# A change to a kernel

A Trainium2 kernel in Tile for eight cores. Each change is traced through the code before it is run; then its result is given, and at the end why.

## The inputs

From the reference program:

~~~python
D_MODEL = 2048
BATCH = 1
SEQ = 256
DEPTH = 1
N_HEADS = 8
HEAD_DIM = 128
ATTN_W = N_HEADS * HEAD_DIM
MOBA_BLOCK = 256
MOBA_TOPK = 3
Q_CHUNK = 64
POOL_WINDOWS = (2, 4, 8, 16)
POOL_GROUPS = len(POOL_WINDOWS)
POOL_W = 1024
POOL_GW = POOL_W // POOL_GROUPS
IN_W = 3 * ATTN_W + POOL_W
N_BRANCH = 2
D_FF = 5632
CONV_W = 3
ROPE_THETA = 10000.0
EPS = 1e-6
NEG = -1e30
kernel_name = "hybrid_moba_pool_convffn_block"
_drawn_inputs = setup_float32
def setup_float32(seed: int = 0) -> dict:
    key = jax.random.key(0)
    ks = jax.random.split(key, 20)
    nrm = lambda k, shape, s: jax.random.normal(k, shape, jnp.float32) * s
    L = DEPTH
    return {
        "x": nrm(ks[0], (BATCH, SEQ, D_MODEL), 1.0),
        "c": nrm(ks[1], (BATCH, D_MODEL), 1.0),
        "w_ada": nrm(ks[2], (L, D_MODEL, 6 * D_MODEL), 0.1 * D_MODEL ** -0.5),
        "b_ada": nrm(ks[3], (L, 6 * D_MODEL), 0.02),
        "norm_mix_g": 1.0 + nrm(ks[4], (L, D_MODEL), 0.02),
        "w_in": nrm(ks[5], (L, D_MODEL, IN_W), D_MODEL ** -0.5),
        "q_norm_g": 1.0 + nrm(ks[6], (L, HEAD_DIM), 0.02),
        "k_norm_g": 1.0 + nrm(ks[7], (L, HEAD_DIM), 0.02),
        "w_pool_grp": nrm(ks[8], (L, POOL_GROUPS, POOL_GW, POOL_GW), POOL_GW ** -0.5),
        "pool_scale": 1.0 + nrm(ks[9], (L, POOL_W), 0.02),
        "w_attn_br": nrm(ks[10], (L, ATTN_W, D_MODEL), ATTN_W ** -0.5),
        "w_pool_br": nrm(ks[11], (L, POOL_W, D_MODEL), POOL_W ** -0.5),
        "w_gate": nrm(ks[12], (L, D_MODEL, N_BRANCH * D_MODEL), D_MODEL ** -0.5),
        "b_gate": nrm(ks[13], (L, N_BRANCH * D_MODEL), 0.02),
        "w_o": nrm(ks[14], (L, D_MODEL, D_MODEL), D_MODEL ** -0.5),
        "norm_ffn_g": 1.0 + nrm(ks[15], (L, D_MODEL), 0.02),
        "w_up": nrm(ks[16], (L, D_MODEL, 2 * D_FF), D_MODEL ** -0.5),
        "conv_w": nrm(ks[17], (L, CONV_W, 2 * D_FF), CONV_W ** -0.5),
        "conv_b": nrm(ks[18], (L, 2 * D_FF), 0.02),
        "w_down": nrm(ks[19], (L, D_FF, D_MODEL), D_FF ** -0.5),
    }
def setup_float32(seed=0):
    import zlib
    import numpy as np
    out = dict(_drawn_inputs(seed))
    spreads = {}
    factors = {'b_ada': 3.54,
     'norm_mix_g': 8.0,
     'q_norm_g': 8.0,
     'k_norm_g': 8.0,
     'pool_scale': 28.126,
     'w_attn_br': 7.155,
     'w_gate': 4.617,
     'b_gate': 40.801,
     'norm_ffn_g': 24.214,
     'conv_b': 26.253}
    for name, (base, spread) in spreads.items():
        noise = np.random.default_rng([zlib.crc32(name.encode()), seed]).standard_normal(out[name].shape)
        drawn = base * np.exp(spread * noise) if base else spread * noise
        out[name] = __import__('jax').numpy.asarray(drawn.astype(out[name].dtype))
    for name, factor in factors.items():
        out[name] = (out[name] * factor).astype(out[name].dtype)
    return out
def setup_inputs():
    return {k: jnp.asarray(v).astype(jnp.bfloat16) for k, v in setup_float32(0).items()}
~~~

## The kernel

This version passes the check below.

~~~python
import numpy as np
import ml_dtypes
import concourse.bass as bass
from concourse.libnrt import PhysicalAddress
from concourse.replica_groups import get_dma_mask_from_physical, get_hbm_peer, logical_to_physical_core_id
from concourse import mybir
AX = ("core_a", "core_b", "hbm")
BF = mybir.dt.bfloat16
F32 = mybir.dt.float32
ACT = mybir.ActivationFunctionType
ALU = mybir.AluOpType
X = mybir.AxisListType.X
GROUPS = [list(range(8))]
EPS = 1e-6
D = 2048
def input_shard_spec():
    return {
        "w_in": (None, "hbm", None),
        "x": (None, None, AX),
        "norm_mix_g": (None, AX),
        "norm_ffn_g": (None, AX),
        "w_attn_br": (None, None, AX),
        "w_pool_br": (None, None, AX),
        "w_o": (None, None, AX),
        "w_down": (None, None, AX),
        "w_pool_grp": (None, ("core_a", "core_b"), None, "hbm"),
        "pool_scale": (None, AX),
    }
def _constants():
    s = np.arange(256)
    inv = 10000.0 ** (-np.arange(64, dtype=np.float32) / 64)
    ang = s.astype(np.float32)[:, None] * inv[None, :]
    rope = np.stack([np.cos(ang), np.sin(ang)], 1).astype(np.float32)
    rope = rope.reshape(2, 128, 2, 64).transpose(1, 0, 2, 3).reshape(128, 256)
    pools = []
    for w in (2, 4, 8, 16):
        m = np.zeros((128, 272), np.float32)
        for c in range(272):
            t, n = (c, w) if c < 256 else (c - 256, min(c - 255, w))
            m[max(0, t - w + 1):t + 1, c] = 1.0 / n
            if t < 128:
                m[t, c] -= 1.0
        pools.append(m)
    pools = np.stack(pools).astype(ml_dtypes.bfloat16)
    return np.ascontiguousarray(rope.astype(np.float16)), pools
def kernel(tc, ins, outs):
    nc = tc.nc
    PE, V, S, G, SP = nc.tensor, nc.vector, nc.scalar, nc.gpsimd, nc.sync
    rope_np, pool_np = _constants()
    rope_d = nc.inline_tensor(rope_np, name="rope_tab")
    pool_d = nc.inline_tensor(pool_np, name="pool_tab")
    pida = S.snap(S.partition_id())
    pidg = G.snap(G.partition_id())
    pidg2 = G.snap(pidg // 2)
    from contextlib import ExitStack
    with ExitStack() as es:
        wp = es.enter_context(tc.sbuf_pool(name="wp", bufs=1))
        cp = es.enter_context(tc.sbuf_pool(name="cp", bufs=1))
        gp = es.enter_context(tc.sbuf_pool(name="gp", bufs=1))
        tp = es.enter_context(tc.sbuf_pool(name="tp", bufs=3))
        ps = es.enter_context(tc.psum_pool(name="ps", bufs=1))
        es.enter_context(tc.manual_schedule())
        def bank(shape, dtype, name, tag="small"):
            return ps.tile(shape, dtype, name=name, tag=tag, bufs=4)
        def tmp(name, shape=(128, 256), dtype=F32):
            return tp.tile(list(shape), dtype, name=name, tag="t1k", bufs=13)
        stream = []
        window = 1000000
        def wait_for(d, earlier):
            tc.add_manual_dep(
                d.ins, earlier.ins.name,
                mybir.DependencyInfo(mybir.DependencyClass.Sync, mybir.DependencyReason.DATA),
                reason="order")
        def stream_dma(out, in_, window=window):
            d = SP.dma_start(out=out, in_=in_)
            size = int(np.prod(out.shape)) * 2
            cum = (stream[-1][1] if stream else 0) + size
            done = [i for i, c in stream if cum - c >= window]
            if done:
                tc.add_manual_dep(
                    d.ins, done[-1].ins.name,
                    mybir.DependencyInfo(mybir.DependencyClass.Sync, mybir.DependencyReason.DATA),
                    reason="pace")
            stream.append((d, cum))
            return d
        xrow = cp.tile([128, 2, 256], BF, name="xrow")
        S.dma_start(out=xrow[:], in_=ins["x"][0].rearrange("(t p) c -> p t c", p=128))
        va = cp.tile([30, 128], BF, name="va")
        S.dma_start(out=va[0:16, :], in_=ins["c"][0].rearrange("(k p) -> k p", p=128))
        wgrp = cp.tile([128, 2, 128], BF, name="wgrp")
        S.dma_start(out=wgrp[:], in_=ins["w_pool_grp"][0, 0].rearrange("(p k) d -> p k d", k=2))
        im = cp.tile([128, 256], BF, name="im")
        identb, maskb = im[:, 0:128], im[:, 128:256]
        G.memset(im[:], 0.0)
        G.affine_select(identb, identb, [[-1, 128]], ALU.not_equal, 1.0, 0, 1)
        G.affine_select(maskb, maskb, [[-1, 128]], ALU.is_ge, -1e30, 0, 1)
        bada = ins["b_ada"][0].rearrange("(f r j c) -> f r j c", f=6, r=8, j=2)
        for j in range(2):
            S.dma_start(out=va[16 + 6 * j:22 + 6 * j, :], in_=bada[:, bass.ds(pida, 1), j, :].rearrange("f r c -> (f r) c"))
        S.dma_start(out=va[28:30, :], in_=ins["norm_mix_g"][0].rearrange("(j c) -> j c", j=2))
        slots = dict(tag="w", bufs=11)
        ada = ins["w_ada"][0].rearrange("(k p) (f r c) -> p k f r c", p=128, f=6, r=8)
        win = ins["w_in"][0].rearrange("(k p) (f r c) -> p k f r c", p=128, f=4, r=4)
        wgt = ins["w_gate"][0].rearrange("(k p) (f r c) -> p k f r c", p=128, f=2, r=8)
        wup = ins["w_up"][0].rearrange("(k p) (f r c) -> p k f r c", p=128, f=2, r=8)
        def sl(v, k0, k1, f, who=None, c0=None, c1=None):
            return v[:, k0:k1, f, bass.ds(pid if who is None else who, 1), c0:c1].rearrange("p k r c -> p k (r c)")
        def wtile(name, shape):
            return wp.tile(shape, BF, name=name, **slots)
        ada1, w_in, w_u, w_gate, w_o, w_dn = [], [], [], [], [], []
        wpb = wp.tile([128, 8, 256], BF, name="wpb")
        wpbv = ins["w_pool_br"][0].rearrange("(k p) c -> p k c", p=128)
        stream_dma(wpb[:, 0:4, :], wpbv[:, 0:4, :])
        pid = SP.snap(SP.partition_id())
        pid2 = SP.snap(pid // 2)
        pidp = PE.snap(PE.partition_id())
        hb = PE.snap(pidp % 2)
        half4, own, oth = PE.snap(hb * 4), PE.snap(hb * 128), PE.snap(128 - hb * 128)
        for ch in range(4):
            t = wtile(f"ada1_{ch}", [128, 4, 2, 256])
            for f in range(2):
                stream_dma(t[:, :, f, :], sl(ada, 4 * ch, 4 * ch + 4, f))
            ada1.append(t)
        KORD = (0, 2, 4, 6, 1, 3, 5, 7)
        for ch in range(4):
            t = wtile(f"win_{ch}", [128, 2, 4, 256])
            for i in range(2):
                stream_dma(t[:, i, :, :], win[:, KORD[2 * ch + i], :, bass.ds(pid2, 1), :].rearrange("p f r c -> p f (r c)"))
            w_in.append(t)
        def load_halves(t, v, after=None, at=0):
            for q in range(2):
                d = stream_dma(t[:, 4 * q:4 * q + 4, :], v[:, 4 * q:4 * q + 4, :])
                if after is not None and q == at:
                    wait_for(d, after)
        def load_gate(f, h, qs, after=None):
            if qs[0] == 0:
                w_gate.append(wtile(f"wg_{f}{h}", [128, 8, 256]))
            for q in qs:
                d = stream_dma(w_gate[-1][:, 4 * q:4 * q + 4, :], sl(wgt, 8 * h + 4 * q, 8 * h + 4 * q + 4, f))
                if after is not None and q == qs[0]:
                    wait_for(d, after)
        load_gate(1, 0, (0, 1))
        load_gate(1, 1, (0,))
        wab = []
        ada2 = {}
        def load_ada2(f, h, after=None, at=0):
            t = wtile(f"ada2_{f}_{h}", [128, 8, 256])
            load_halves(t, sl(ada, 8 * h, 8 * h + 8, f), after, at)
            ada2.setdefault(f, []).append(t)
        def load_after_projection(after):
            load_gate(1, 1, (1,), after)
            for h in range(2):
                load_gate(0, h, (0, 1))
            stream_dma(wpb[:, 4:8, :], wpbv[:, 4:8, :])
            wab.append(wtile("wab", [128, 8, 256]))
            load_halves(wab[0], ins["w_attn_br"][0].rearrange("(k p) c -> p k c", p=128))
            for h in range(2):
                t = wtile(f"w_o{h}", [128, 8, 256])
                load_halves(t, ins["w_o"][0].rearrange("(k p) c -> p k c", p=128)[:, 8 * h:8 * h + 8, :])
                w_o.append(t)
            load_ada2(2, 0)
        r2b = [cp.tile([128, 258], F32, name=f"r2_{i}") for i in range(6)]
        identf = cp.tile([128, 128], F32, name="identf")
        V.tensor_copy(identf[:], identb)
        onesf = cp.tile([128, 128], F32, name="onesf")
        G.memset(onesf[:], 1.0)
        epsb = cp.tile([128, 1], F32, name="epsb")
        G.memset(epsb[:], EPS)
        mhalf = cp.tile([128, 4], F32, name="mhalf")
        G.memset(mhalf[:], -0.5)
        with tc.collective(replica_groups=GROUPS, sems=24, shared_outs=[]) as cc:
            sems = list(cc.sems)
            def exchange(dst, src, **pattern):
                sem = sems.pop(0)
                cc.shared_outs = [*cc.shared_outs, dst]
                n = cc.remote_dma_broadcast_einops(dst, src, remote_sem=sem, **pattern)
                cc.wait_inc(sem, n, acquire=[dst])
            def gather(dst, src):
                exchange(dst, src, repeat="R p f -> S p R f")
            def rstd_from(ssq, n, width, name):
                m = cp.tile([128, width], F32, name=name + "m")
                V.tensor_scalar(m[:], ssq, 1.0 / n, EPS, ALU.mult, ALU.add)
                r = cp.tile([128, width], F32, name=name)
                G.tensor_tensor(r[:], m[:], mhalf[:, 0:width], ALU.pow)
                return r
            xsq = tmp("xsq")
            ssx = cp.tile([128, 2], F32, name="ssx")
            for t in range(2):
                V.scalar_tensor_tensor(xsq[:], xrow[:, t, :], 1.0, xrow[:, t, :], ALU.mult, ALU.mult, accum_out=ssx[:, t:t + 1])
            ssxa = gp.tile([128, 8, 2], F32, name="ssxa")
            gather(ssxa[:], ssx[:])
            gqkr = cp.tile([1, 256], BF, name="gqkr")
            G.dma_start(out=gqkr[:, 0:128], in_=ins["q_norm_g"][:, :])
            G.dma_start(out=gqkr[:, 128:256], in_=ins["k_norm_g"][:, :])
            onesb = cp.tile([1, 128], BF, name="onesb")
            G.memset(onesb[:], 1.0)
            pt = bank([128, 30], BF, "pt")
            PE.transpose(pt[:], va[:], identb[0:30, 0:30])
            vaT = cp.tile([128, 30], F32, name="vaT")
            V.tensor_copy(vaT[:], pt[:])
            th = cp.tile([128, 16], F32, name="th")
            S.activation(th[:], vaT[:, 0:16], ACT.Tanh, scale=0.5)
            cs2 = cp.tile([128, 16], F32, name="cs2")
            V.scalar_tensor_tensor(cs2[:], th[:], 1.0, vaT[:, 0:16], ALU.add, ALU.mult)
            cs = cp.tile([128, 16], BF, name="cs")
            V.tensor_scalar(cs[:], cs2[:], 0.5, None, ALU.mult)
            ssxs = cp.tile([128, 2], F32, name="ssxs")
            V.tensor_reduce(ssxs[:], ssxa[:].rearrange("p r f -> p f r"), X, ALU.add)
            rx = rstd_from(ssxs[:], D, 2, "rx")
            xh = cp.tile([128, 2, 256], F32, name="xh", tag="c2k", bufs=6)
            for t in range(2):
                V.tensor_scalar(xh[:, t, :], xrow[:, t, :], rx[:, t:t + 1], None, ALU.mult)
            pm = bank([128, 16], F32, "pm")
            for k in range(12):
                for i in range(4):
                    f, j = divmod(i, 2)
                    PE.matmul(pm[:, i:i + 1], ada1[k // 4][:, k % 4, f, 128 * j:128 * j + 128], cs[:, k:k + 1],
                              start=(k == 0 and i == 0), stop=False, skip_group_check=True)
            phx = []
            for j in range(2):
                p = bank([128, 256], F32, "phx")
                for t in range(2):
                    PE.transpose(p[:, 128 * t:128 * t + 128], xh[:, t, 128 * j:128 * j + 128], identf[:])
                phx.append(p)
            for k in range(12, 16):
                for i in range(4):
                    f, j = divmod(i, 2)
                    PE.matmul(pm[:, i:i + 1], ada1[k // 4][:, k % 4, f, 128 * j:128 * j + 128], cs[:, k:k + 1],
                              start=False, stop=(k == 15), skip_group_check=True)
            mod = cp.tile([128, 6, 2], F32, name="mod")
            biasv = vaT[:, 16:28].rearrange("p (j f) -> p f j", j=2)
            V.tensor_tensor(mod[:, 0:2, :], pm[:, 0:4].rearrange("p (f j) -> p f j", j=2), biasv[:, 0:2, :], ALU.add)
            a1 = cp.tile([128, 2], F32, name="a1")
            V.scalar_tensor_tensor(a1[:], mod[:, 1, :], 1.0, vaT[:, 28:30], ALU.add, ALU.mult)
            def warm(n):
                p = bank([128, 256], F32, "warm", "acc")
                for _ in range(n):
                    PE.matmul(p[:], identb, im[:], start=True, stop=True)
            hT = []
            for j in range(2):
                hs = cp.tile([128, 256], BF, name=f"hs{j}")
                V.tensor_scalar(hs[:], phx[j][:], a1[:, j:j + 1], mod[:, 0, j:j + 1], ALU.mult, ALU.add)
                h = gp.tile([128, 8, 256], BF, name=f"hT{j}", tag=f"hT{j}", bufs=1)
                gather(h[:], hs[:])
                hT.append(h)
            gqk = bank([128, 2, 128], F32, "gqk")
            PE.matmul(gqk[:].rearrange("p q c -> p (q c)"), onesb[:], gqkr[:], start=True, stop=True)
            xT = cp.tile([128, 2, 256], F32, name="xT")
            pxt = bank([128, 2, 256], BF, "pxt")
            for j in range(2):
                for t in range(2):
                    PE.transpose(pxt[:, j, 128 * t:128 * t + 128], xrow[:, t, 128 * j:128 * j + 128], identb)
            S.copy(xT[:], pxt[:])
            warm(12)
            ropet = cp.tile([128, 2, 2, 64], mybir.dt.float16, name="ropet")
            G.dma_start(out=ropet[:], in_=rope_d[:, :].rearrange("p (t w c) -> p t w c", t=2, w=2))
            mpool = cp.tile([128, 272], BF, name="mpool")
            G.dma_start(out=mpool[:], in_=pool_d[bass.ds(pidg2, 1), :, :].rearrange("r p s -> p (r s)"))
            vb = cp.tile([7, 128], BF, name="vb")
            bg = ins["b_gate"][0].rearrange("(f r j c) -> f r j c", f=2, r=8, j=2)
            for j in range(2):
                G.dma_start(out=vb[2 * j:2 * j + 2, :], in_=bg[:, bass.ds(pidg, 1), j, :].rearrange("f r c -> (f r) c"))
            G.dma_start(out=vb[4:6, :], in_=ins["norm_ffn_g"][0].rearrange("(j c) -> j c", j=2))
            G.dma_start(out=vb[6:7, :], in_=ins["pool_scale"][:, :])
            def proj_psum(n, name, tag):
                return [bank([128, n], F32, f"{name}{t}", tag) for t in range(2)]
            p_oth, p_own, pu = proj_psum(384, "poth", "acc"), proj_psum(384, "pown", "acc"), proj_psum(256, "pu", "small")
            def proj(p, n, w3, i0, i1):
                for i in range(i0, i1):
                    R, j = divmod(KORD[i], 2)
                    for t in range(2):
                        lt = hT[j][:, bass.ds(half4 + R, 1), 128 * t:128 * t + 128].rearrange("p r s -> p (r s)")
                        PE.matmul(p[t][:].rearrange("p (f c) -> p f c", f=n), lt, w3(i), start=(i == 0), stop=(i == 7))
            def w_qkv(off):
                return lambda i: w_in[i // 2][:, i % 2, 0:3, bass.ds(off, 128)]
            for i0 in (0, 4):
                proj(p_oth, 3, w_qkv(oth), i0, i0 + 4)
                proj(p_own, 3, w_qkv(own), i0, i0 + 4)
            proj(pu, 1, lambda i: w_in[i // 2][:, i % 2, 3:4, :], 0, 8)
            def to_peer(dst, src):
                sem = sems.pop(0)
                cc.shared_outs = [*cc.shared_outs, dst]
                for arm in tc.SwitchCoreId([mybir.EngineType.Pool]):
                    nbr = get_hbm_peer(arm.pa)
                    cc.remote_dma(dst, src, remote_sem=sem, pid=nbr.peer_pid, routing_id=nbr.peer_routing_id,
                                  dma_engine_mask=nbr.peer_dma_mask)
                cc.wait_inc(sem, 16, acquire=[dst])
            sqk = cp.tile([128, 2, 256], F32, name="sqk", tag="c2k", bufs=6)
            S.copy(sqk[:, 0, :], p_oth[0][:, 0:256])
            sqkd = V.tensor_copy(sqk[:, 1, :], p_oth[1][:, 0:256])
            gqkp = gp.tile([128, 2, 256], F32, name="gqkp")
            to_peer(gqkp[:], sqk[:])
            load_after_projection(sqkd)
            CG = cp.tile([128, 2, 2, 128], F32, name="CG", tag="c2k", bufs=6)
            SG = cp.tile([128, 2, 2, 128], F32, name="SG", tag="c2k", bufs=6)
            for q in range(2):
                for hf in range(2):
                    a, b = slice(64 * hf, 64 * hf + 64), slice(64 - 64 * hf, 128 - 64 * hf)
                    V.tensor_tensor(CG[:, :, q, a], ropet[:, :, 0, :], gqk[:, q:q + 1, a].broadcast_to([128, 2, 64]), ALU.mult)
                    V.tensor_tensor(SG[:, :, q, a], ropet[:, :, 1, :], gqk[:, q:q + 1, b].broadcast_to([128, 2, 64]), ALU.mult)
            svu = cp.tile([128, 2, 384], BF, name="svu", tag="gt", bufs=2)
            for t in range(2):
                S.copy(svu[:, t, 0:128], p_oth[t][:, 256:384])
            ssq = cp.tile([128, 4], F32, name="ssq")
            vrow = cp.tile([128, 2, 128], BF, name="vrow")
            urow = cp.tile([128, 2, 256], BF, name="urow")
            qk = cp.tile([128, 2, 2, 128], F32, name="qk", tag="c2k", bufs=6)
            qraw = cp.tile([128, 2, 256], F32, name="qraw", tag="c2k", bufs=6)
            tab = cp.tile([128, 2], F32, name="tab")
            S.activation(tab[:, 0:1], epsb[:], ACT.Sqrt)
            vown = cp.tile([128, 2, 128], F32, name="vown")
            for t in range(2):
                S.copy(vown[:, t, :], p_own[t][:, 256:384])
            for t in range(2):
                V.tensor_tensor(qraw[:, t, :], p_own[t][:, 0:256], gqkp[:, t, :], ALU.add)
                for q in range(2):
                    S.activation(xsq[:, 0:128], qraw[:, t, 128 * q:128 * q + 128], ACT.Square, accum_out=ssq[:, 2 * t + q:2 * t + q + 1])
            rqkm = cp.tile([128, 4], F32, name="rqkm")
            S.activation(rqkm[:], ssq[:], ACT.Sqrt, bias=epsb[:], scale=1.0 / 128)
            for t in range(2):
                S.copy(svu[:, t, 128:384], pu[t][:])
            S.activation(tab[:, 1:2], epsb[:], ACT.Exp)
            for t in range(2):
                pq = qraw[:, t, :].rearrange("p (q h c) -> p q h c", q=2, h=2)
                ra = tmp("ra", (128, 2, 128))
                V.tensor_tensor(ra[:], qraw[:, t, :].rearrange("p (q c) -> p q c", q=2), CG[:, t, :, :], ALU.mult)
                rb = tmp("rb", (128, 2, 128))
                V.tensor_tensor(rb[:, :, 0:64], pq[:, :, 1, :], SG[:, t, :, 0:64], ALU.mult)
                V.tensor_tensor(rb[:, :, 64:128], pq[:, :, 0, :], SG[:, t, :, 64:128], ALU.mult)
                e = (G, V)[t]
                e.tensor_tensor(qk[:, t, :, 0:64], ra[:, :, 0:64], rb[:, :, 0:64], ALU.subtract)
                e.tensor_tensor(qk[:, t, :, 64:128], ra[:, :, 64:128], rb[:, :, 64:128], ALU.add)
            gvu = gp.tile([128, 2, 384], BF, name="gvu")
            to_peer(gvu[:], svu[:])
            vc = cp.tile([4, 2, 704], BF, name="vc")
            vcr = cp.tile([4, 2, 64], BF, name="vcr")
            cw = ins["conv_w"][0].rearrange("j (f r c) -> j f r c", f=2, r=8)
            cb = ins["conv_b"].rearrange("o (f r c) -> o f r c", f=2, r=8)
            for (v, c0, c1) in ((vc, 0, 704), (vcr, 0, 64)):
                G.dma_start(out=v[0:3, :, :], in_=cw[:, :, bass.ds(pidg, 1), c0:c1].rearrange("j f r c -> j f (r c)"))
                G.dma_start(out=v[3:4, :, :], in_=cb[:, :, bass.ds(pidg, 1), c0:c1].rearrange("o f r c -> o f (r c)"))
            rqk = cp.tile([128, 4], F32, name="rqk")
            V.reciprocal(rqk[:], rqkm[:])
            qs = cp.tile([128, 2], F32, name="qs")
            for t in (1, 0):
                V.tensor_scalar(qk[:, t, 1, :], qk[:, t, 1, :], rqk[:, 2 * t + 1:2 * t + 2], None, ALU.mult)
            for t in range(2):
                V.tensor_scalar(qs[:, t:t + 1], rqk[:, 2 * t:2 * t + 1], 128 ** -0.5, None, ALU.mult)
            pg = {}
            def gate(i, k0, k1):
                f, j = divmod(i, 2)
                if k0 == 0:
                    pg[i] = bank([128, 256], F32, "pg", "acc")
                for k in range(k0, k1):
                    R, jj = divmod(k, 2)
                    PE.matmul(pg[i][:], w_gate[2 * (1 - f) + k // 8][:, k % 8, 128 * j:128 * j + 128], hT[jj][:, R, :],
                              start=(k == 0), stop=(k == 15))
            gate(2, 0, 16)
            gate(3, 0, 2)
            pqk = bank([128, 2, 256], F32, "pqk")
            for q in range(2):
                for t in (1, 0):
                    PE.transpose(pqk[:, q, 128 * t:128 * t + 128], qk[:, t, q, :], identf[:])
            qkT = cp.tile([128, 2, 256], F32, name="qkT", tag="c2k", bufs=6)
            S.copy(qkT[:, 0, :], pqk[:, 0, :])
            V.tensor_copy(qkT[:, 1, :], pqk[:, 1, :])
            for t in range(2):
                V.tensor_tensor(urow[:, t, :], pu[t][:], gvu[:, t, 128:384], ALU.add)
            pvb = bank([128, 8], BF, "pvb")
            PE.transpose(pvb[:, 0:7], vb[:], identb[0:7, 0:7])
            vbT = cp.tile([128, 7], F32, name="vbT")
            S.copy(vbT[:], pvb[:, 0:7])
            hbg = cp.tile([128, 4], F32, name="hbg")
            S.mul(hbg[:], vbT[:, 0:4], 0.5)
            gate(3, 2, 12)
            pscr, prs = [], []
            for t in range(2):
                w = 128 * t + 128
                p = bank([128, 256], F32, "pscr")
                for kt in range(t + 1):
                    kb = slice(128 * kt, 128 * kt + 128)
                    PE.matmul(p[:, kb], qkT[:, 0, 128 * t:128 * t + 128], qkT[:, 1, kb], start=True, stop=(kt < t))
                PE.matmul(p[:, w - 128:w], identb, maskb, start=False, stop=True)
                pscr.append(p)
            pd = bank([128, 2, 256], F32, "pd")
            for h in range(2):
                u0, u1 = (urow[:, t, :].rearrange("p (c k) -> p k c", k=2)[:, h, :] for t in range(2))
                PE.matmul(pd[:, h, 0:16], u0, mpool[:, 256:272], start=True, stop=True)
                PE.matmul(pd[:, h, 16:128], u0, mpool[:, 16:128], start=True, stop=True)
                PE.matmul(pd[:, h, 128:256], u0, mpool[:, 128:256], start=True, stop=False)
                PE.matmul(pd[:, h, 128:256], u1, mpool[:, 0:128], start=False, stop=True)
            for t in range(2):
                w = 128 * t + 128
                mx = tp.tile([128, 1], F32, name="mx")
                V.tensor_reduce(mx[:], pscr[t][:, 0:w], X, ALU.max)
                nb = tp.tile([128, 1], F32, name="nb")
                V.tensor_scalar(nb[:], mx[:], qs[:, t:t + 1], -1.0, ALU.mult, ALU.mult)
                V.tensor_tensor(vrow[:, t, :], vown[:, t, :], gvu[:, t, 0:128], ALU.add)
                pr = tmp("pr")
                sm = tp.tile([128, 1], F32, name="sm")
                S.activation(pr[:, 0:w], pscr[t][:, 0:w], ACT.Exp, bias=nb[:], scale=qs[:, t:t + 1], accum_out=sm[:])
                prs.append((pr, sm))
            ds = cp.tile([128, 2, 256], BF, name="ds")
            S.copy(ds[:], pd[:])
            gt = [cp.tile([128, 2, 256], F32, name=f"gt{f}", tag="gt", bufs=2) for f in range(2)]
            def gate_tanh(i):
                f, j = divmod(i, 2)
                S.activation(gt[f][:, j, :], pg[i][:], ACT.Tanh, bias=hbg[:, 2 * j + f:2 * j + f + 1], scale=0.5)
            pmx = bank([128, 256], F32, "pmx")
            gate(3, 12, 16)
            gate(0, 0, 6)
            for kk in range(2):
                PE.matmul(pmx[:], wgrp[:, kk, :], ds[:, kk, :], start=(kk == 0), stop=(kk == 1))
            mxs = cp.tile([128, 256], BF, name="mxs")
            pbs = []
            for t in range(2):
                w = 128 * t + 128
                pr, sm = prs[t]
                rs = tp.tile([128, 1], F32, name="rs")
                V.reciprocal(rs[:], sm[:])
                pb = tmp("pb", (128, 256), BF)
                V.tensor_scalar(pb[:, 0:w], pr[:, 0:w], rs[:], None, ALU.mult)
                pbs.append(pb)
            V.tensor_scalar(mxs[:], pmx[:], vbT[:, 6:7], None, ALU.mult)
            mx8 = gp.tile([128, 8, 256], BF, name="mx8", tag="mx8", bufs=1)
            gather(mx8[:], mxs[:])
            gate_tanh(2)
            gate_tanh(3)
            gate(0, 6, 12)
            PT = cp.tile([128, 2, 256], BF, name="PT")
            ppt = bank([128, 2, 256], BF, "ppt")
            for t in range(2):
                for kt in range(t + 1):
                    PE.transpose(ppt[:, kt, 128 * t:128 * t + 128], pbs[t][:, 128 * kt:128 * kt + 128], identb)
            V.tensor_copy(PT[:, 0, :], ppt[:, 0, :])
            V.tensor_copy(PT[:, 1, 128:256], ppt[:, 1, 128:256])
            gate(0, 12, 16)
            gate(1, 0, 2)
            pav = bank([128, 256], F32, "pav")
            PE.matmul(pav[:, 0:128], vrow[:, 0, :], PT[:, 0, 0:128], start=True, stop=True)
            PE.matmul(pav[:, 128:256], vrow[:, 0, :], PT[:, 0, 128:256], start=True, stop=False)
            PE.matmul(pav[:, 128:256], vrow[:, 1, :], PT[:, 1, 128:256], start=False, stop=True)
            as_ = cp.tile([128, 256], BF, name="as_")
            asd = S.copy(as_[:], pav[:])
            aT = gp.tile([128, 8, 256], BF, name="aT", tag="aT", bufs=1)
            gather(aT[:], as_[:])
            load_ada2(2, 1, asd)
            for h in range(2):
                load_ada2(4, h)
            gate_tanh(0)
            gate(1, 2, 16)
            gate_tanh(1)
            m2s = []
            for j in range(2):
                pyp = bank([128, 256], F32, "pyp")
                for k in range(8):
                    PE.matmul(pyp[:], wpb[:, k, 128 * j:128 * j + 128], mx8[:, k, :], start=(k == 0), stop=(k == 7))
                m2 = tmp("m2")
                V.scalar_tensor_tensor(m2[:], gt[1][:, j, :], 1.0, pyp[:], ALU.add, ALU.mult)
                m2s.append(m2)
            mT = []
            for j in range(2):
                pya = bank([128, 256], F32, "pya")
                for k in range(8):
                    PE.matmul(pya[:], wab[0][:, k, 128 * j:128 * j + 128], aT[:, k, :], start=(k == 0), stop=(k == 7))
                m1 = tmp("m1")
                V.scalar_tensor_tensor(m1[:], gt[0][:, j, :], 1.0, pya[:], ALU.add, ALU.mult)
                ms = cp.tile([128, 256], BF, name=f"ms{j}")
                msd = V.tensor_tensor(ms[:], m1[:], m2s[j][:], ALU.add)
                m = gp.tile([128, 8, 256], BF, name=f"mT{j}", tag=f"mT{j}", bufs=1)
                gather(m[:], ms[:])
                mT.append(m)
            for h in range(2):
                load_ada2(3, h, msd if h == 0 else None)
            pvc = bank([128, 11, 4], F32, "pvc")
            for ti in range(11):
                lt = vc[:, ti // 5, 64 + 128 * (ti % 5):192 + 128 * (ti % 5)] if ti < 10 else vcr[:].rearrange("p f c -> p (f c)")
                PE.matmul(pvc[:, ti, :], lt, identb[0:4, 0:4], start=True, stop=True)
            cwT = cp.tile([128, 11, 4], F32, name="cwT")
            S.copy(cwT[:], pvc[:])
            nws = cp.tile([128, 11], F32, name="nws")
            V.tensor_tensor(nws[:], cwT[:, :, 2], cwT[:, :, 1], ALU.add)
            V.scalar_tensor_tensor(nws[:], nws[:], -1.0, cwT[:, :, 0], ALU.mult, ALU.subtract)
            pm2 = bank([128, 1, 2], F32, "pm2")
            pm3r = bank([128, 2, 2], F32, "pm3r")
            def mod2(f):
                for j in range(2):
                    for k in range(16):
                        PE.matmul((pm2 if f == 2 else pm3r)[:, 0 if f == 2 else f - 3, j:j + 1], ada2[f][k // 8][:, k % 8, 128 * j:128 * j + 128], cs[:, k:k + 1],
                                  start=(k == 0), stop=(k == 15))
            mod2(2)
            warm(9)
            mod2(4)
            po = [bank([128, 256], F32, "po", "acc") for _ in range(2)]
            for jj in range(2):
                for j in range(2):
                    for R in range(8):
                        k = 2 * R + jj
                        PE.matmul(po[j][:], w_o[k // 8][:, k % 8, 128 * j:128 * j + 128], mT[jj][:, R, :],
                                  start=(jj == 0 and R == 0), stop=(jj == 1 and R == 7))
            a2 = cp.tile([128, 2], F32, name="a2")
            V.tensor_tensor(mod[:, 4, :], pm3r[:, 1, :], biasv[:, 4, :], ALU.add)
            V.scalar_tensor_tensor(a2[:], mod[:, 4, :], 1.0, vbT[:, 4:6], ALU.add, ALU.mult)
            V.tensor_tensor(mod[:, 2, :], pm2[:, 0, :], biasv[:, 2, :], ALU.add)
            g1h = cp.tile([128, 2], F32, name="g1h")
            V.tensor_scalar(g1h[:], mod[:, 2, :], 0.5, None, ALU.mult)
            xs = [cp.tile([128, 256 + 4 * j], BF, name=f"xs{j}") for j in range(2)]
            xa = [gp.tile([128, 8, 258 + 2 * j], BF, name=f"xa{j}") for j in range(2)]
            xsd = []
            x1T = cp.tile([128, 2, 256], F32, name="x1T")
            sq1 = cp.tile([128, 2, 256], F32, name="sq1", tag="c2k", bufs=6)
            for j in range(2):
                V.scalar_tensor_tensor(x1T[:, j, :], po[j][:], g1h[:, j:j + 1], xT[:, j, :], ALU.mult, ALU.add)
                S.square(sq1[:, j, :], x1T[:, j, :])
                xsd.append(V.tensor_scalar(xs[j][:, 0:256], x1T[:, j, :], a2[:, j:j + 1], None, ALU.mult))
                if j == 0:
                    gather(xa[0][:, :, 0:256], xs[0][:])
            mod2(3)
            V.tensor_tensor(mod[:, 3, :], pm3r[:, 0, :], biasv[:, 3, :], ALU.add)
            for j in range(2):
                shd = V.tensor_copy(xs[1][:, 258 - 2 * j:260 - 2 * j], mod[:, 3, j:j + 1].broadcast_to([128, 2]))
            gather(xa[1][:], xs[1][:])
            V.tensor_copy(xa[0][:, :, 256:258], xa[1][:, :, 258:260])
            w_up0, w_up1 = [], []
            for (lst, c0, c1) in ((w_up0, 0, 320), (w_up1, 320, 704)):
                for ch in range(4):
                    t = wp.tile([128, 4, 2, c1 - c0], BF, name=f"wup{c0}_{ch}")
                    for f in range(2):
                        d = stream_dma(t[:, :, f, :], sl(wup, 4 * ch, 4 * ch + 4, f, None, c0, c1))
                        if c0 == 0 and ch == 1 and f == 0:
                            wait_for(d, shd)
                    lst.append(t)
            wdv = ins["w_down"][0].rearrange("(r q) c -> q r c", r=8)
            w_dr = wp.tile([128, 4, 256], BF, name="w_dr")
            def load_dn(c):
                t = wtile(f"wdn_{c}", [128, 8, 256])
                for q in range(2):
                    stream_dma(t[:, 4 * q:4 * q + 4, :], wdv[64 + 128 * c:192 + 128 * c, 4 * q:4 * q + 4, :], *((3000000,) if c == 4 else ()))
                w_dn.append(t)
            load_dn(0)
            load_dn(1)
            wdr = ins["w_down"][0].rearrange("(a b q) c -> b q a c", a=4, b=2)
            for b in range(2):
                stream_dma(w_dr[64 * b:64 * b + 64, :, :], wdr[b, 0:64, :, :])
            for h in range(2):
                load_ada2(5, h)
            for c in range(2, 5):
                load_dn(c)
            og = []
            for t in range(2):
                ogt = gp.tile([128, 8, 256], BF, name=f"og{t}")
                og.append(ogt)
            pss = bank([128, 2], F32, "pss")
            for t in range(2):
                for j in range(2):
                    PE.matmul(pss[:, t:t + 1], sq1[:, j, 128 * t:128 * t + 128], onesf[:, 0:1], start=(j == 0), stop=(j == 1))
            ss1 = cp.tile([128, 2], F32, name="ss1")
            S.copy(ss1[:], pss[:])
            ss1a = gp.tile([128, 8, 2], F32, name="ss1a")
            gather(ss1a[:], ss1[:])
            wl = cp.tile([128, 16, 2, 64], BF, name="wl", tag="wl", bufs=1)
            S.copy(wl[:, 0:4, :, :], w_up0[0][:, :, :, 0:64])
            V.tensor_copy(wl[:, 4:8, :, :], w_up0[1][:, :, :, 0:64])
            ss1s = cp.tile([128, 2], F32, name="ss1s")
            V.tensor_reduce(ss1s[:], ss1a[:].rearrange("p r f -> p f r"), X, ALU.add)
            r1 = rstd_from(ss1s[:], D, 2, "r1")
            px1 = bank([128, 2, 256], F32, "px1")
            for t in range(2):
                for j in range(2):
                    PE.transpose(px1[:, t, 128 * j:128 * j + 128], x1T[:, j, 128 * t:128 * t + 128], identf[:])
            warm(5)
            x1r = cp.tile([128, 2, 256], F32, name="x1r")
            S.copy(x1r[:], px1[:])
            dgs = []
            for t in range(2):
                dg = tmp("dg", (128, 128))
                V.tensor_scalar(dg[:], identf[:], r1[:, t:t + 1], None, ALU.mult)
                dgs.append(dg)
            for ch in range(2, 4):
                G.tensor_copy(wl[:, 4 * ch:4 * ch + 4, :, :], w_up0[ch][:, :, :, 0:64])
            pup = {}
            def lhs_up(ti, k):
                if ti == 10:
                    return wl[:, k, :, :].rearrange("p f c -> p (f c)")
                f, c = divmod(ti, 5)
                if c < 2:
                    return w_up0[k // 4][:, k % 4, f, 64 + 128 * c:192 + 128 * c]
                return w_up1[k // 4][:, k % 4, f, 128 * (c - 2):128 * (c - 2) + 128]
            def up_mm(ti, R, jj, first, last, n=258):
                PE.matmul(pup[ti][:, 0:n], lhs_up(ti, 2 * R + jj), xa[jj][:, R, 0:n], start=first, stop=last, skip_group_check=True)
            conv, pre = {}, {}
            def up_read(ti):
                p = pup[ti]
                r2 = r2b[len(pre) % 6]
                V.tensor_scalar(r2[:, 0:2], p[:, 256:258], -1.0, None, ALU.mult)
                V.tensor_tensor(r2[:, 2:258], p[:, 0:256], rb1[:], ALU.mult)
                kc = tp.tile([128, 1], F32, name="kc", bufs=8)
                V.scalar_tensor_tensor(kc[:], r2[:, 0:1], nws[:, ti:ti + 1], cwT[:, ti, 3:4], ALU.mult, ALU.add)
                c0 = tmp("c0")
                S.activation(c0[:], r2[:, 2:258], ACT.Identity, bias=kc[:], scale=cwT[:, ti, 2:3])
                pre[ti] = (r2, c0)
            mid = {}
            def up_conv_a(ti):
                r2, c0 = pre[ti]
                a1 = tmp("a1")
                S.activation(a1[:], r2[:, 1:257], ACT.Copy, scale=cwT[:, ti, 1:2])
                c1 = tmp("c1")
                G.tensor_tensor(c1[:], c0[:], a1[:], ALU.add)
                mid[ti] = c1
            def up_conv_b(ti):
                c2 = tmp("c2")
                V.scalar_tensor_tensor(c2[:], pre[ti][0][:, 0:256], cwT[:, ti, 0:1], mid[ti][:], ALU.mult, ALU.add)
                conv[ti] = c2
            def up_conv(ti):
                r2, c0 = pre[ti]
                c1 = tmp("c1")
                V.scalar_tensor_tensor(c1[:], r2[:, 1:257], cwT[:, ti, 1:2], c0[:], ALU.mult, ALU.add)
                c2 = tmp("c2")
                V.scalar_tensor_tensor(c2[:], r2[:, 0:256], cwT[:, ti, 0:1], c1[:], ALU.mult, ALU.add)
                conv[ti] = c2
            hid = {}
            tanhs = {}
            def glu_tanh(c):
                n = 128 if c < 5 else 64
                a = conv[c if c < 5 else 10][0:n, :]
                t = tmp("tg")
                S.activation(t[0:n, :], a, ACT.Tanh, scale=0.5)
                tanhs[c] = t
            ugs = {}
            def glu_u(c):
                n = 128 if c < 5 else 64
                a = conv[c if c < 5 else 10][0:n, :]
                u = tmp("ug")
                V.scalar_tensor_tensor(u[0:n, :], tanhs[c][0:n, :], 1.0, a, ALU.add, ALU.mult)
                ugs[c] = u
            def glu(c):
                n = 128 if c < 5 else 64
                if c < 5:
                    b = conv[5 + c][:]
                else:
                    cb2 = tmp("cb2", (64, 256))
                    V.tensor_copy(cb2[:], conv[10][64:128, :])
                    b = cb2[:]
                hs = cp.tile([n, 256], BF, name=f"hid{c}")
                V.tensor_tensor(hs[:], ugs[c][0:n, :], b, ALU.mult)
                hg = gp.tile([n, 8, 256], BF, name=f"hidg{c}", tag=("hT0", "hT1", "mx8", "aT", "mT0", "mT1")[c], bufs=1)
                if c == 4:
                    for t in range(2):
                        gather(hg[:, :, 128 * t:128 * t + 128], hs[:, 128 * t:128 * t + 128])
                else:
                    gather(hg[:], hs[:])
                hid[c] = hg
            group0 = [0, 5, 1, 6, 10]
            by_f = [0, 1, 5, 6, 10]
            for ti in by_f:
                pup[ti] = bank([128, 258], F32, "pup", "acc" if ti < 10 else "small")
                for R in range(2):
                    up_mm(ti, R, 0, R == 0, False, 256)
            for ti in by_f:
                for R in range(2):
                    PE.matmul(pup[ti][:, 256:258], lhs_up(ti, 2 * R), xa[1][:, R, 258:260], start=False, stop=False, skip_group_check=True)
                for R in range(2):
                    up_mm(ti, R, 1, False, False)
            for R0 in (2,):
                for ti in by_f:
                    for R in (R0, R0 + 1):
                        for jj in range(2):
                            up_mm(ti, R, jj, False, False)
            prb = bank([128, 256], F32, "prb")
            for t in range(2):
                PE.matmul(prb[:, 128 * t:128 * t + 128], onesf[:], dgs[t][:], start=True, stop=True)
            rb1 = cp.tile([128, 256], F32, name="rb1")
            S.copy(rb1[:], prb[:])
            for ti in group0:
                for R in range(4, 8):
                    for jj in range(2):
                        up_mm(ti, R, jj, False, R == 7 and jj == 1)
            up_read(0)
            up_read(5)
            up_conv(0)
            up_conv_a(5)
            glu_tanh(0)
            up_read(1)
            glu_u(0)
            up_conv_b(5)
            glu(0)
            up_read(6)
            up_conv(1)
            up_conv_a(6)
            glu_tanh(1)
            up_read(10)
            glu_u(1)
            up_conv_b(6)
            glu(1)
            up_conv(10)
            glu_tanh(5)
            glu_u(5)
            glu(5)
            def pair(ts, tag):
                for R in range(8):
                    for ti in ts:
                        if R == 0:
                            pup[ti] = bank([128, 258], F32, "pup", tag)
                        for jj in range(2):
                            up_mm(ti, R, jj, R == 0 and jj == 0, R == 7 and jj == 1)
            pair((2, 7, 3, 8), "acc")
            pair((4, 9), "small")
            up_read(2)
            up_read(7)
            h5 = cp.tile([128, 4, 256], BF, name="h5", tag="c2k", bufs=6)
            hv = hid[5][:].rearrange("p (a b) f -> p a b f", b=2)
            for c in (2, 3, 4):
                up_conv_a(5 + c)
                up_conv(c)
                glu_tanh(c)
                if c < 4:
                    up_read(c + 1)
                    S.copy(h5[64 * (c - 2):64 * (c - 1), :, :], hv[:, :, c - 2, :])
                glu_u(c)
                up_conv_b(5 + c)
                glu(c)
                if c < 4:
                    up_read(c + 6)
            def to_root(dst, src):
                sem = sems.pop(0)
                cc.shared_outs = [*cc.shared_outs, dst]
                for arm in tc.SwitchCoreId([mybir.EngineType.Pool]):
                    if arm.logical % 8:
                        cc.remote_dma_broadcast_einops(dst, src, remote_sem=sem, repeat="R p f -> S p R f")
                cc.wait_inc(sem, 14, acquire=[dst])
            pd = [bank([128, 256], F32, "pdn", "acc") for _ in range(2)]
            def down(t, c, first=False, last=False):
                ts = slice(128 * t, 128 * t + 128)
                if c == 5:
                    for a in range(4):
                        PE.matmul(pd[t][:], h5[:, a, ts], w_dr[:, a, :], start=False, stop=False)
                    return
                for R in range(8):
                    PE.matmul(pd[t][:], hid[c][:, R, ts], w_dn[c][:, R, :], start=first and R == 0, stop=last and R == 7)
            for t in range(2):
                down(t, 0, first=True)
                down(t, 1)
            pm3 = bank([128, 2], F32, "pm3")
            for j in range(2):
                for k in range(16):
                    PE.matmul(pm3[:, j:j + 1], ada2[5][k // 8][:, k % 8, 128 * j:128 * j + 128], cs[:, k:k + 1], start=(k == 0), stop=(k == 15))
            for c in (5, 2):
                for t in range(2):
                    down(t, c)
            V.tensor_tensor(mod[:, 5, :], pm3[:], biasv[:, 5, :], ALU.add)
            pg2 = bank([128, 256], F32, "pg2")
            g2r = cp.tile([128, 256], F32, name="g2r")
            dg2s = []
            for j in range(2):
                dg2 = tmp("dg2", (128, 128))
                V.tensor_scalar(dg2[:], identf[:], mod[:, 5, j:j + 1], 0.5, ALU.mult, ALU.mult)
                dg2s.append(dg2)
            for j in range(2):
                PE.matmul(pg2[:, 128 * j:128 * j + 128], onesf[:], dg2s[j][:], start=True, stop=True)
            S.copy(g2r[:], pg2[:])
            for t in range(2):
                down(t, 3)
            for t in range(2):
                down(t, 4, last=True)
                y = tmp("y")
                V.tensor_tensor(y[:], pd[t][:], g2r[:], ALU.mult)
                ogt = og[t]
                ob = cp.tile([128, 256], BF, name=f"ob{t}")
                V.tensor_tensor(ob[:], y[:], x1r[:, t, :], ALU.add)
                S.copy(ogt[:, 0, :], ob[:])
                for h in range(2):
                    rows = slice(64 * h, 64 * h + 64)
                    to_root(ogt[rows], ob[rows])
                    SP.dma_start(out=outs[0][0, 128 * t + 64 * h:128 * t + 64 * h + 64, :], in_=ogt[rows].rearrange("p r f -> p (r f)"))
~~~

## The check

Each version is built for the chip and then run in the instruction-level simulator with its race detector on. The run must end, and the outputs must be finite and agree with the reference within bounds. A version can fail by a data race, a semaphore race, a deadlock, NaN or inf, wrong values, a read of memory that it has not written, or a refusal by the build. The simulator fills memory that was never written with NaN and refuses most reads of bytes that still belong to an earlier tile. Tile gives a tile its slot at its first write; tiles of one tag take their slots in the order in which the code first writes them, while other ready work may be reordered; a deadlock over slots is found when the kernel is built. The race detector takes semaphore waits and drains, with what follows from them, as order. Queue order serves between TensorE's matmuls and transposes, except in the row-tile case below; on another engine it does not order a compute instruction's write after an earlier compute instruction's read, whatever the distance. It also counts as data races, when nothing orders them, two engines on one PSUM bank and 32-partition quadrant, reads included; two matmuls from different row tiles of one tiling mode into one bank and quadrant; and two Pool instructions in which different Q7 cores both read or both write the same 16 partitions, the cores being counted from each operand's start partition. A wait on an engine's compute instruction covers its earlier compute instructions. Most reads of SBUF or PSUM bytes last written under another tensor's name are refused, padding included.

## Change 1, to the kernel above

~~~diff
--- before.py
+++ after.py
@@ -549,6 +549,8 @@
             og = []
             for t in range(2):
                 ogt = gp.tile([128, 8, 256], BF, name=f"og{t}")
+                if t:
+                    G.memset(ogt[:], 0.0)
                 og.append(ogt)
             pss = bank([128, 2], F32, "pss")
             for t in range(2):
@@ -721,13 +723,6 @@
                 glu(c)
                 if c < 4:
                     up_read(c + 6)
-            def to_root(dst, src):
-                sem = sems.pop(0)
-                cc.shared_outs = [*cc.shared_outs, dst]
-                for arm in tc.SwitchCoreId([mybir.EngineType.Pool]):
-                    if arm.logical % 8:
-                        cc.remote_dma_broadcast_einops(dst, src, remote_sem=sem, repeat="R p f -> S p R f")
-                cc.wait_inc(sem, 14, acquire=[dst])
             pd = [bank([128, 256], F32, "pdn", "acc") for _ in range(2)]
             def down(t, c, first=False, last=False):
                 ts = slice(128 * t, 128 * t + 128)
@@ -764,11 +759,15 @@
                 down(t, 4, last=True)
                 y = tmp("y")
                 V.tensor_tensor(y[:], pd[t][:], g2r[:], ALU.mult)
-                ogt = og[t]
-                ob = cp.tile([128, 256], BF, name=f"ob{t}")
-                V.tensor_tensor(ob[:], y[:], x1r[:, t, :], ALU.add)
-                S.copy(ogt[:, 0, :], ob[:])
-                for h in range(2):
-                    rows = slice(64 * h, 64 * h + 64)
-                    to_root(ogt[rows], ob[rows])
-                    SP.dma_start(out=outs[0][0, 128 * t + 64 * h:128 * t + 64 * h + 64, :], in_=ogt[rows].rearrange("p r f -> p (r f)"))
+                V.tensor_tensor(og[t][:, 0, :], y[:], x1r[:, t, :], ALU.add)
+            pieces = [(t, slice(64 * h, 64 * h + 64)) for t in range(2) for h in range(2)]
+            recv = [sems.pop(0) for _ in pieces]
+            cc.shared_outs = [*cc.shared_outs, *(og[t][rows] for t, rows in pieces)]
+            for arm in tc.SwitchCoreId([mybir.EngineType.Pool, mybir.EngineType.SP]):
+                if arm.logical % 8:
+                    for sem, (t, rows) in zip(recv, pieces):
+                        cc.remote_dma_broadcast_einops(og[t][rows], og[t][rows, 0, :], remote_sem=sem, repeat="R p f -> S p R f")
+                for sem, (t, rows) in zip(recv, pieces):
+                    cc.wait_inc(sem, 14, acquire=[og[t][rows]])
+                    if arm.logical % 8 == 0:
+                        SP.dma_start(out=outs[0][0, 128 * t + rows.start:128 * t + rows.stop, :], in_=og[t][rows].rearrange("p r f -> p (r f)"))
~~~

### Trace

**1. Hunks.**
- After `ogt = gp.tile(...)`: `if t: G.memset(ogt[:], 0.0)`, a Pool write of all of `og1` ([128, 8, 256] BF, 4096 bytes a partition). `og0` gets none.
- `to_root` is deleted: one `sems.pop(0)`, one `shared_outs` extension, a Pool switch and `cc.wait_inc(sem, 14)` per call.
- The tail drops `ob0`, `ob1` and `S.copy(ogt[:, 0, :], ob[:])`. V now writes `og[t][:, 0, :]`.
- `pieces` has four entries and `recv` pops four semaphores. `shared_outs` grows once, by four slices.
- One `SwitchCoreId` over Pool and SP holds the sends, the waits and the output DMAs. The DMAs are issued only in the arm with `arm.logical % 8 == 0`.

**2. The memset's operand and slot.** `G.memset(ogt[:], 0.0)` has an SBUF BF output, starts at partition 0 and covers 128 partitions. No PSUM is touched. `og0` and `og1` are different names in `gp` with no explicit tag, so they share no slot with each other or with the `hidg` tiles, which use `hT0`, `hT1`, `mx8`, `aT`, `mT0` and `mT1`. The first write of `og1` moves earlier but does not have to wait for a slot. In space, two [128, 256] BF tiles (512 bytes each per partition) go away and nothing is added.

Pool neighbours include the `ss1a` send and the `mhalf`-based `pow` for `r1`, after it, and the earlier collective issues. None uses `og1` bytes, and all start at partition 0, so each Q7 core keeps its own 16 partitions.

**3. Could a peer's data reach core X's `og1` before X's memset has ended, and so be zeroed?** The memset covers slots 1 to 7, which are remote targets, so an order across cores is required. Issue order on Pool is not enough: the Trainium skill's GPSIMD page says that completion gates only what waits on the instruction's semaphore. The chain on X is as follows:
- The memset precedes, on Pool, `G.tensor_tensor(r[:], m[:], mhalf[:, 0:width], ALU.pow)` for `r1`.
- V waits for `r1` in `V.tensor_scalar(dg[:], identf[:], r1[:, t:t + 1], ...)`. A wait on an engine's compute instruction covers its earlier compute instructions, the memset among them.
- `dg` feeds `prb`, `prb` feeds `rb1`, `rb1` feeds `up_read`, and that leads to `conv`, `ugs` and `hs`.
- `gather(hg...)` sends `hs` from X.
- Peer P runs `down(t, 4, last=True)` on `hid[4]`, acquired from all eight cores including X, then writes its own `og` and sends it.

Every link after the first, which is Pool's own order, is a data dependency with a wait. P's write to X's `og1` therefore follows X's memset. The line that closes it is the `dg` read of `r1`.

**4. Who writes each byte the root reads?** The root reads `og[t][rows].rearrange("p r f -> p (r f)")`, eight slots. Slot 0 comes from `V.tensor_tensor(og[t][:, 0, :], ...)` on the root. Slots 1 to 7 come from logical cores 1 to 7 through `"R p f -> S p R f"`. Nothing is missing for t=0 without a memset, nor for t=1. For t=1, V's write of slot 0 follows the memset on another engine; this is a tracked WAW within one tile. The tile name `og{t}` is the same at the writes and the read.

**5. Does source overlap destination?** The source is `og[t][rows, 0, :]`, slot 0; the call's destination is all of `og[t][rows]`. On core 3 the sender reads slot 0 and its pattern writes slot 3, its own copy included if the broadcast contains it. Slot 0 would be written only by R=0, and `if arm.logical % 8` keeps that core from sending. So no incoming byte lands on slot 0 of any core, and the send's read is disjoint from every remote write. The source shape [64, 256] equals that of the former `ob[rows]`. The acquire names the whole slice, but it comes after the sends in the code, so an added edge from the send's read points forward and makes no cycle.

**6. Semaphore counts.** The loop runs t=0 h=0, t=0 h=1, t=1 h=0, t=1 h=1, with one semaphore each. Pops: `ssxa` 1, two `hT` 3, `gqkp` 4, `gvu` 5, `mx8` 6, `aT` 7, two `mT` 9, `xa0` and `xa1` 11, `ss1a` 12, `hidg` 0, 1, 5, 2, 3 gives 17, `hidg4` twice 19, `recv` 23. That is within `sems=24`.

Each semaphore gets 7 senders at 2 each, 14, the value waited for. No piece shares its semaphore, so another piece's arrival cannot meet a wait.

**7. Is `wait_inc` inside the arms executed too often?** In the trace the loop names each semaphore in eight arms, but a core takes one arm, so at run time each semaphore is waited on once. Whether the builder keeps a running total over arms is not printed. No shown line makes a later arm ask for 28, and a failure may not rest on that unseen code.

**8. Can the arms block each other?** In arms 1 to 7, four sends are issued before the first wait. In arm 0 there are only waits and then DMAs. All sends depend on V writes made before the switch, so no send needs another core's receive in the same block. The root's first wait needs only the seven sends. No cycle is seen. The single `shared_outs` extension comes after both V writes and adds no dependence on a receive.

**9. Output DMA.** SP is listed in the switch, so `SP.dma_start` is on an allowed engine. It follows `wait_inc(..., acquire=[og[t][rows]])`, which orders the remote bytes, and V's slot 0 write precedes the switch as a dependency. Rows: `128 * t + rows.start` gives 0, 64, 128 and 192, ending at 64, 128, 192 and 256. Four disjoint ranges cover SEQ.

Cores 1 to 7 no longer write `outs[0]`. In the version before, slot 0 on those cores held their own columns instead of the root's, so their copies did not hold the reference result either; only the root's copy can be the compared one.

**10. Removed waits.** `S.copy` took `ob` into slot 0; V now writes the same rounded value straight there. Bytes and dtype match, and no other reader of `ob` remains.

**11. Weighing.** No fault follows from the printed lines. The riskiest new access is the Pool memset over slots that peers later write, closed by V's wait on `r1` ahead of the `hid` gathers. Remaining doubt lies in the builder's treatment of waits inside the arms, about which the Trainium skill does not say. The forecast is that the check is passed.

Verdict before the run: it passes the check (chance of passing: 68 in 100).

### Result

The version passed the check.

## Why change 1 passed

A near version failed with a semaphore race:

~~~text
concourse.bass_interp.WorkerRaceCondition: Worker process crashed during simulation: 2 (exit code 1), 3 (exit code 1), 4 (exit code 1), 5 (exit code 1), 6 (exit code 1), 7 (exit code 1), 8 (exit code 1)
Worker 2 raised bass_rust.SemaphoreRace: SP (I-18974) waits for semaphore $120 collective_19_88 >= 14, which counts Pool (I-5859) (incremented it to 16), but core 1 (I-2545), which incremented it to 2, is not ordered after it: on hardware it may land before the wait and be what the wait sees instead.
(The other workers' errors are in this exception's `raised`, and on stderr.)
~~~

From that version to this one:

~~~diff
--- before.py
+++ after.py
@@ -765,8 +765,9 @@
             cc.shared_outs = [*cc.shared_outs, *(og[t][rows] for t, rows in pieces)]
             for arm in tc.SwitchCoreId([mybir.EngineType.Pool, mybir.EngineType.SP]):
+                if arm.logical % 8:
+                    for sem, (t, rows) in zip(recv, pieces):
+                        cc.remote_dma_broadcast_einops(og[t][rows], og[t][rows, 0, :], remote_sem=sem, repeat="R p f -> S p R f")
                 for sem, (t, rows) in zip(recv, pieces):
-                    if arm.logical % 8:
-                        cc.remote_dma_broadcast_einops(og[t][rows], og[t][rows, 0, :], remote_sem=sem, repeat="R p f -> S p R f")
-                    else:
-                        cc.wait_inc(sem, 14, acquire=[og[t][rows]])
+                    cc.wait_inc(sem, 14, acquire=[og[t][rows]])
+                    if arm.logical % 8 == 0:
                         SP.dma_start(out=outs[0][0, 128 * t + rows.start:128 * t + rows.stop, :], in_=og[t][rows].rearrange("p r f -> p (r f)"))
~~~

The easiest place to break was the receive count on the seven sending cores. `remote_dma_broadcast_einops` with `repeat=` pushes to every core, so each sender's `og` semaphores also rise: seven senders at 2 each make 14. In the tool, `cc.wait_inc` by default only announces a count, and a join pads arms that announced less up to the largest total.

In the near version `cc.wait_inc(sem, 14, ...)` stood under `else`, so only the root's arm announced 14. On the others the join would add 14 itself. The message fits: Pool (I-5859) "incremented it to 16", which is 14 on top of the 2 from core 1 (I-2545). A wait for 14 could then be met by the pad or by remote arrivals, and nothing orders the latter. The message does not name the pad, but seven sends at 2 each reach 14 at most, so an increment to 16 cannot come from sends alone. Workers 2 to 8, seven of them, failed.

Here `cc.wait_inc(sem, 14, acquire=[og[t][rows]])` stands outside both `if` lines, so every arm announces 14 and no pad is needed. The removed `to_root` likewise had its `wait_inc` outside the arms.

The new memset is ordered too: V's `dg` reads `r1`, a later Pool result, before any `hid` gather.

On a chip. No chip run of this version is shown, and a pass in the simulator leaves that open.

The trace in hindsight. The forecast was right. Step 3 closed the memset across cores and steps 4 to 6 the bytes and counts, but the riskiest line was not the memset: it was the `wait_inc` made in every arm, which step 7 left open and step 11 carried as doubt.

Step 7, "at run time each semaphore is waited on once": `wait_inc` executes nothing by default; it announces 14 in each arm, and dependents or the kernel's end wait.

Step 8, "there are only waits and then DMAs": arm 0 holds four announcements and four DMAs that wait on them. The "first wait" that step 8 sees in arms 1 to 7 is likewise an announcement, which holds no engine.

The recount agrees: 19 pops before `recv`, 23 after, 7 × 2 = 14. The result settles step 7's running-total doubt. Step 7 rested on builder behaviour not printed.

To carry over. When receives move into per-core switch arms and every core gets the same arrivals, as here, check that every arm in which the semaphore rises announces that count, senders included, because the join pads an arm that announces less and that increment races with the remote ones.
